# A change to a kernel

A Trainium2 kernel in raw Bass. Each change is traced through the code before it is run; then its result is given, and at the end why.

## The inputs

From the reference program:

~~~python
D_MODEL = 2048
BATCH = 1
SEQ = 1024
DEPTH = 1
DEC_BATCH = 8
DEC_SEQ = 16
PAST_LEN = 512
CHUNK = 64
Q_BLOCK = 128
EPS = 1e-6
D_CONV = D_MODEL // 2
CONV_WIDTH = 3
D_ATTN = D_MODEL - D_CONV
N_HEADS = 8
HEAD_DIM = D_ATTN // (2 * N_HEADS)
V_DIM = 2 * HEAD_DIM
D_PROJ = 3 * D_CONV + 3 * D_ATTN
SPLITS = (D_CONV, 2 * D_CONV, 3 * D_CONV, 3 * D_CONV + D_ATTN, 3 * D_CONV + 2 * D_ATTN)
N_GROUPS = 4
EXPERTS_PER_GROUP = 8
N_EXPERTS = N_GROUPS * EXPERTS_PER_GROUP
TOP_K = 2
D_EXPERT = 512
kernel_name = "hymba_conv_diffattn_hiermoe_stream_step"
_drawn_inputs = setup_inputs
def setup_inputs(seed: int = 0) -> dict:
    key = jax.random.key(seed)
    ks = jax.random.split(key, 24)
    nrm = lambda k, s, sc: jax.random.normal(k, s, jnp.float32) * sc
    L = DEPTH
    return {
        "x_prompt": nrm(ks[0], (BATCH, SEQ, D_MODEL), 1.0),
        "x_sample": nrm(ks[1], (DEC_BATCH, DEC_SEQ, D_MODEL), 1.0),
        "cache_k": nrm(ks[2], (L, DEC_BATCH, PAST_LEN, N_HEADS, 2, HEAD_DIM), 1.0),
        "cache_v": nrm(ks[3], (L, DEC_BATCH, PAST_LEN, N_HEADS, V_DIM), 1.0),
        "state_conv": nrm(ks[4], (L, DEC_BATCH, CONV_WIDTH - 1, D_CONV), 1.0),
        "norm_mix": 1.0 + nrm(ks[5], (L, D_MODEL), 0.02),
        "w_in": nrm(ks[6], (L, D_MODEL, D_PROJ), D_MODEL ** -0.5),
        "conv_w": nrm(ks[7], (L, CONV_WIDTH, D_CONV), CONV_WIDTH ** -0.5),
        "lambda_q1": nrm(ks[8], (L, HEAD_DIM), 0.1),
        "lambda_k1": nrm(ks[9], (L, HEAD_DIM), 0.1),
        "lambda_q2": nrm(ks[10], (L, HEAD_DIM), 0.1),
        "lambda_k2": nrm(ks[11], (L, HEAD_DIM), 0.1),
        "head_norm": 1.0 + nrm(ks[12], (L, V_DIM), 0.02),
        "w_out": nrm(ks[13], (L, D_MODEL, D_MODEL), D_MODEL ** -0.5),
        "norm_ffn": 1.0 + nrm(ks[14], (L, D_MODEL), 0.02),
        "w_router_group": nrm(ks[15], (L, D_MODEL, N_GROUPS), D_MODEL ** -0.5),
        "b_router_group": nrm(ks[16], (L, N_GROUPS), 0.01),
        "w_router_expert": nrm(ks[17], (L, D_MODEL, N_EXPERTS), D_MODEL ** -0.5),
        "b_router_expert": nrm(ks[18], (L, N_EXPERTS), 0.01),
        "w_expert_in": nrm(ks[19], (L, N_EXPERTS, D_MODEL, 2 * D_EXPERT), D_MODEL ** -0.5),
        "w_expert_out": nrm(ks[20], (L, N_EXPERTS, D_EXPERT, D_MODEL), D_EXPERT ** -0.5),
        "norm_final": 1.0 + nrm(ks[21], (D_MODEL,), 0.02),
    }
def setup_inputs(seed=0):
    import zlib
    import numpy as np
    out = dict(_drawn_inputs(seed))
    spreads = {}
    factors = {'lambda_k1': 6.625,
     'lambda_q2': 6.894,
     'head_norm': 9.5,
     'b_router_group': 15.372,
     'b_router_expert': 14.56,
     'norm_final': 7.59,
     'norm_ffn': 3.838}
    for name, (base, spread) in spreads.items():
        noise = np.random.default_rng([zlib.crc32(name.encode()), seed]).standard_normal(out[name].shape)
        drawn = base * np.exp(spread * noise) if base else spread * noise
        out[name] = __import__('jax').numpy.asarray(drawn.astype(out[name].dtype))
    for name, factor in factors.items():
        out[name] = (out[name] * factor).astype(out[name].dtype)
    return out
~~~

## The kernel

This version passes the check below. Parts that the changes do not touch are left out, as marked.

~~~python
from contextlib import ExitStack
import numpy as np
import concourse.bass as bass
from concourse import mybir
F32 = mybir.dt.float32
F32R = mybir.dt.float32r
I32 = mybir.dt.int32
U32 = mybir.dt.uint32
ALU = mybir.AluOpType
ACT = mybir.ActivationFunctionType
AX = mybir.AxisListType
ds = bass.ds
P = 128
D = 2048
PROMPT = 1024
STREAMS = 8
NEW = 16
PAST = 512
TOK = PROMPT + STREAMS * NEW
NT = TOK // P
KT = D // P
HALF = KT // 2
NB = 3
BLK = TOK // NB
DC = D // 2
CH = DC // P
HEADS = 8
DH = 64
VD = 128
# ... lines 30 to 35 left out
EXPERTS = GROUPS * PER
# ... lines 37 to 47 left out
class Ctx:
    def __init__(self, nc, io):
        self.nc, self.io, self.in_use = nc, io, []
        self.passed = nc.alloc_semaphore("passed")
    def sem(self, name):
        self.in_use.append(self.nc.alloc_semaphore(name))
        return self.in_use[-1]
# ... lines 55 to 58 left out
    def start_at_one(self, eng, *sems):
        for sem in sems:
            eng.sem_inc(sem, 1)
    def hold(self, eng):
        eng.sem_inc(self.passed, 1)
    def sems(self, name, n):
        return [self.sem(f"{name}{i}") for i in range(n)]
# ... lines 66 to 76 left out
    nc, io, sem = c.nc, c.io, c.sem
# ... lines 78 to 177 left out
def weight_chunks(c, tag, w_raw, w_hi, w_lo):
# ... lines 179 to 186 left out
    def split_chunk(pool, n):
        for half in range(2):
            part = slice(half * HALF, (half + 1) * HALF)
# ... lines 190 to 195 left out
    def products(pe, n, half, z, x_hi, x_lo):
        pe.wait_ge(split[half], n + 2)
        for b in range(NB):
            if half == 0:
                pe.wait_ge(z_kept[b], n + 1)
            cols = slice(b * BLK, (b + 1) * BLK)
# ... lines 202 to 213 left out
def phase_project(c, hT_hi, hT_lo):
    nc, io, sem = c.nc, c.io, c.sem
    NCONV = 3 * CH
    with ExitStack() as mem:
        def sb(name, shape, dt=F32):
            return mem.enter_context(nc.sbuf_tensor(name, shape, dt))
# ... lines 220 to 232 left out
        zeroed, step = sem("p_zeroed"), sem("p_conv_step")
# ... lines 234 to 240 left out
        with nc.Block() as block:
# ... lines 242 to 249 left out
            def _(pool):
                pool.memset(up[:, 0:2], 0.0).then_inc(zeroed, 1)
# ... lines 252 to 254 left out
            def _(pe):
                c.start_at_one(pe, *first_counts, e_stored, rows_stored, rows_ready)
                def turn_back(m):
                    pe.wait_ge(e_ready, m + 1 + 2 * CH)
# ... lines 259 to 273 left out
                pe.wait_ge(rows_ready, 2 * CH)
                turn_back(2 * CH - 1)
                pe.wait_ge(rows_ready, 2 * CH + 1)
# ... lines 277 to 280 left out
            def _(dve):
# ... lines 282 to 285 left out
                dve.wait_ge(zeroed, 1)
                with dve.Fori(0, CH) as t:
# ... lines 288 to 290 left out
                    dve.tensor_copy(us[:, :, 0:2], c.taps[:, ds(t, 1), 0:2 * STREAMS].rearrange(
                        "p a (s r) -> p (a s) r", s=STREAMS)).then_inc(step, 1)
                    dve.wait_ge(z_kept[2], t * 3 + 2)
                    for b in range(2):
                        dve.wait_ge(z_done[b], t * 3 + 3)
                        dve.tensor_tensor(up[:, 2 + b * BLK:2 + (b + 1) * BLK], z[:, b, 0:BLK],
                                          xs[:, b * BLK:(b + 1) * BLK], ALU.mult).then_inc(z_kept[b], 1)
                    dve.wait_ge(z_done[2], t * 3 + 3)
                    dve.tensor_tensor(up[:, 2 + 2 * BLK:2 + PROMPT], z[:, 2, 0:cut], xs[:, 2 * BLK:PROMPT],
                                      ALU.mult).then_inc(step, 1)
                    dve.tensor_tensor(us[:, :, es], z[:, 2, cut:BLK].rearrange("p (s r) -> p s r", s=STREAMS), ys,
                                      ALU.mult).then_inc(z_kept[2], 1)
                    dve.wait_ge(z_kept[2], t * 3 + 3)
                    dve.wait_ge(z_kept[1], t * 3 + 3)
                    dve.wait_ge(step, t * STEPS + 2)
                    dve.tensor_copy(tail[:, ds(t, 1), 0:2].rearrange("p a b -> p (a b)"), up[:, PROMPT:PROMPT + 2]).then_inc(step, 1)
                    dve.tensor_copy(tail[:, ds(t, 1), 2:2 + 2 * STREAMS].rearrange("p a (s r) -> p (a s) r", s=STREAMS),
                                    us[:, :, NEW:NEW + 2]).then_inc(step, 1)
                    def tap(j):
                        return c.taps[:, ds(t, 1), 2 * STREAMS + j:2 * STREAMS + j + 1].rearrange("p a b -> p (a b)")
                    dve.tensor_scalar(xs[:, 0:PROMPT], up[:, 0:PROMPT], tap(0), None, ALU.mult).then_inc(step, 1)
                    dve.tensor_scalar(ys, us[:, :, 0:NEW], tap(0), None, ALU.mult).then_inc(step, 1)
                    for j in (1, 2):
                        dve.wait_ge(step, t * STEPS + 4 + 2 * j)
                        dve.scalar_tensor_tensor(xs[:, 0:PROMPT], up[:, j:j + PROMPT], tap(j), xs[:, 0:PROMPT], ALU.mult,
                                                 ALU.add).then_inc(step, 1)
                        dve.scalar_tensor_tensor(ys, us[:, :, j:j + NEW], tap(j), ys, ALU.mult, ALU.add).then_inc(step, 1)
                    dve.wait_ge(step, t * STEPS + STEPS)
                    dve.wait_ge(e_stored, 16 * t + 1)
                    for b in range(NB):
                        dve.wait_ge(z_done[b], t * 3 + 4)
                        dve.tensor_tensor(e[:, b * BLK:(b + 1) * BLK], z[:, b, 0:BLK], xs[:, b * BLK:(b + 1) * BLK],
                                          ALU.mult).then_inc(z_kept[b], 1)
                    dve.wait_ge(z_kept[2], t * 3 + 4)
                    dve.sem_inc(e_ready, 1)
                with dve.Fori(0, CH) as t:
                    dve.wait_ge(e_stored, 16 * (t + CH) + 1)
                    for b in range(NB):
                        dve.wait_ge(z_done[b], t + NCONV + 2)
                        dve.tensor_scalar(e[:, b * BLK:(b + 1) * BLK], z[:, b, 0:BLK], SCALE, None, ALU.mult).then_inc(z_kept[b], 1)
                    dve.wait_ge(z_kept[2], t + NCONV + 2)
                    dve.sem_inc(e_ready, 1)
                def keep_rows(m):
                    dve.wait_ge(rows_stored, 16 * m + 1)
                    for b in range(NB):
                        dve.wait_ge(e_turned, NB * m + b + 1)
                        cp = dve.tensor_copy(rows[:, b * NB:(b + 1) * NB, :],
                                             tp[:, b, tr].rearrange("p (a q) -> p a q", a=NB))
                    cp.then_inc(rows_ready, 1)
# ... lines 340 to 346 left out
                keep_e(0, 16 * 2 * CH)
                with dve.Fori(1, CH + 1) as m:
                    keep_rows(m - 1)
                    keep_e(m, (m + 2 * CH) * 16)
                with dve.Fori(CH + 1, 2 * CH) as m:
                    keep_rows(m - 1)
                    keep_e(m, 16 * 3 * CH)
                keep_rows(2 * CH - 1)
                dve.wait_ge(tail_turned, 1)
                dve.tensor_copy(tail_rows[:].rearrange("p (a q) -> p a q", a=2), tp[0:2 + 2 * STREAMS, 0:2, :]).then_inc(tail_kept, 1)
            @block.scalar
            def _(act):
                with act.Fori(0, 2 * CH) as t:
                    act.wait_ge(e_ready, t + 1)
                    act.dma_start(io.chunks[ds(t, 1), :, :].rearrange("a p n -> (a p) n"), e[:]).then_inc(e_stored, 16)
                def store_rows(dram, m, done):
                    act.wait_ge(rows_ready, done + 2)
                    act.dma_start(dram.rearrange("(t p) n -> p t n", p=P)[:, :, ds(m * P, P)], rows[:]).then_inc(rows_stored, 16)
                with act.Fori(0, CH) as m:
                    act.wait_ge(e_ready, m + 2 * CH + 1)
                    act.dma_start(io.chunks[ds(m + 2 * CH, 1), :, :].rearrange("a p n -> (a p) n"), e[:]).then_inc(e_stored, 16)
                    store_rows(io.k_all, m, m)
                with act.Fori(0, CH) as m:
                    store_rows(io.v_all, m, m + CH)
                act.wait_ge(tail_kept, 1)
                act.dma_start(io.conv_all, tail_rows[:]).then_inc(tail_stored, 16)
                act.wait_ge(tail_stored, 16)
                act.wait_ge(rows_stored, 16 * 2 * CH + 1)
                act.wait_ge(e_stored, 16 * 3 * CH + 1)
def head_norm(dve, o, ssq, rstd, step, root_ready):
    dve.wait_ge(root_ready, 1)
    dve.reciprocal(rstd[:], ssq[:]).then_inc(step, 1)
    dve.wait_ge(step, 3)
    dve.tensor_tensor(o, o, rstd[:].unsqueeze(2).to_broadcast([P, HEADS, VD]), ALU.mult).then_inc(step, 1)
    dve.wait_ge(step, 4)
def norm_sums(dve, o, square, ssq, step):
    dve.tensor_tensor(square, o, o, ALU.mult).then_inc(step, 1)
    dve.wait_ge(step, 1)
    dve.tensor_reduce(ssq[:], square, AX.X, ALU.add).then_inc(step, 1)
# ... lines 386 to 599 stand in the diff
    with ExitStack() as mem:
        def sb(name, shape, dt=F32):
            return mem.enter_context(nc.sbuf_tensor(name, shape, dt))
        q = sb("a_q", [P, 2, PROMPT])
        k = sb("a_k", [P, 2, PROMPT])
        v = sb("a_v", [P, 2, QT, VD])
        pr = sb("a_pr", [P, 2, 2, PROMPT])
        at = sb("a_at", [P, 2, PROMPT])
        o = sb("a_o", [P, 2, QT, VD])
        nb, l, rl = (sb(f"a_{n}", [P, 2, 2]) for n in ("nb", "l", "rl"))
        cf = sb("a_cf", [P, 1])
        mask_q, mask_k = sb("a_mask_q", [P, P]), sb("a_mask_k", [P, P // 2])
        ssq, rstd = sb("a_ssq", [P, QT]), sb("a_rstd", [P, QT])
        a_raw = sb("a_raw", [P, TOK])
        square = a_raw[:, 0:QT * VD].rearrange("p (a b) -> p a b", a=QT)
        s_ps = mem.enter_context(nc.psum_tensor("a_s", [P, 2, PROMPT], F32))
        t_ps = mem.enter_context(nc.psum_tensor("a_t", [P, 2, 512], F32))
        o_ps = mem.enter_context(nc.psum_tensor("a_o_ps", [P, 2, 512], F32))
        head_loaded, head_used = c.sems("a_head_loaded", 2), c.sems("a_head_used", 2)
        scores_done, exp_done, bias_ready = c.sems("a_scores_done", 2), c.sems("a_exp_done", 2), c.sems("a_bias_ready", 2)
        step, mixed, mask_step = sem("a_step"), sem("a_mixed"), sem("a_mask_step")
        turned, t_kept = c.sems("a_turned", 2), c.sems("a_t_kept", 2)
        at_ready, pv_done, o_kept = sem("a_at_ready"), sem("a_pv_done"), sem("a_o_kept")
        sums_ready, root_ready, rstd_ready, scaled, normed = (sem(f"a_{n}") for n in ("sums_ready", "root_ready", "rstd_ready", "scaled", "normed"))
        squared, out_hi, out_done = sem("a_squared"), sem("a_out_hi"), sem("a_out_done")
        raw_loaded, split_hi, split_lo = sem("a_raw_loaded"), sem("a_split_hi"), sem("a_split_lo")
        so, so_square = (pr[:, slot, 1, :].rearrange("p (a b) -> p a b", a=HEADS) for slot in range(2))
        so_ssq, so_rstd = sb("a_so_ssq", [P, HEADS]), sb("a_so_rstd", [P, HEADS])
        so_loaded, so_step, so_root, so_normed, so_hi = (sem(f"a_so_{n}") for n in ("loaded", "step", "root", "normed", "hi"))
        STEPS = 2
        TURNS = {7: (0, 1), 0: (2,), 1: (3,), 2: (4,), 3: (5,), 4: (6, 7), 5: (8, 9), 6: (10, 11), "out": (12, 13),
                 "streams": (2, 3), "last out": (4, 5)}
# ... lines 632 to 637 left out
        def pair(body, eng):
            body(0, True)
            with eng.Fori(1, HEADS // 2) as it:
                body(it, False)
        with nc.Block() as block:
            @block.gpsimd
            def _(pool):
# ... lines 645 to 647 left out
                for m in range(2):
                    pool.memset(mask_q[m * DH:m * DH + 1, 0:P // 2], MASKED).then_inc(mask_step, 1)
                pool.wait_ge(mask_step, 4)
                with pool.Fori(0, HEADS // 2) as it:
                    for s in range(2):
                        h = 2 * it + s
                        pool.dma_start(a_raw[:], io.chunks[ds(h, 1), :, :].rearrange("a p n -> (a p) n")).then_inc(raw_loaded, 16)
                        pool.wait_ge(raw_loaded, 16 * (h + 1))
                        c.hold(pool)
                        hi = a_hi[:, ds(h, 1), :].rearrange("p a b -> p (a b)")
                        pool.tensor_copy(hi, a_raw[:]).then_inc(split_hi, 1)
                        pool.wait_ge(split_hi, h + 1)
                        pool.tensor_tensor(a_lo[:, ds(h, 1), :].rearrange("p a b -> p (a b)"), a_raw[:], hi, ALU.subtract).then_inc(split_lo, 1)
                        pool.wait_ge(o_kept, QT * (h + 1))
                        pool.wait_ge(split_lo, h + 2)
                        pool.tensor_tensor(square, o[:, s], o[:, s], ALU.mult).then_inc(squared, 1)
                        pool.wait_ge(rstd_ready, h + 1)
                        pool.tensor_tensor(o[:, s], o[:, s], rstd[:].unsqueeze(2).to_broadcast([P, QT, VD]), ALU.mult).then_inc(scaled, 1)
                        pool.wait_ge(scaled, h + 1)
                        pool.tensor_tensor(o[:, s], o[:, s], c.hn[:].unsqueeze(1).to_broadcast([P, QT, VD]), ALU.mult).then_inc(normed, 1)
            @block.sync
            def _(sp):
                with sp.Fori(0, HEADS // 2) as it:
                    for s in range(2):
# ... lines 672 to 674 left out
                        sp.dma_start(q[:, s, :], io.chunks[ds(h + CH, 1), :, 0:PROMPT].rearrange("a p n -> (a p) n")).then_inc(head_loaded[s], 16)
                        sp.dma_start(k[:, s, :], io.chunks[ds(h + 2 * CH, 1), :, 0:PROMPT].rearrange("a p n -> (a p) n")).then_inc(head_loaded[s], 16)
                        sp.dma_start(v[:, s, :, :], io.v_all[0:PROMPT, ds(h * VD, VD)].rearrange("(t p) e -> p t e", p=P)).then_inc(head_loaded[s], 16)
                sp.wait_ge(mixed, HEADS * QT)
                sp.dma_start(so, io.o_new.rearrange("p (a b) -> p a b", a=HEADS)).then_inc(so_loaded, 16)
            @block.tensor
            def _(pe):
                c.start_at_one(pe, *head_used, *exp_done, *t_kept, split_lo)
                def scores(s, i, g):
                    w = P * (i + 1)
                    for m in range(2):
                        part = slice(m * DH, (m + 1) * DH)
                        pe.wait_ge(exp_done[m], g + 1)
                        for b in range(0, P * (i + 1), 512):
                            e = min(b + 512, P * (i + 1))
                            mm = pe.matmul(s_ps[:, m, b:e], q[part, s, i * P:(i + 1) * P], k[part, s, b:e], start=True, stop=e < w)
                        mm = pe.matmul(s_ps[:, m, w - P // 2:w], mask_q[part, :], mask_k[part, :], start=False, stop=True)
                        mm.then_inc(scores_done[m], 1)
# ... lines 693 to 746 left out
            def _(dve):
                def bias(i, g):
                    for m in range(2):
                        dve.wait_ge(scores_done[m], g + 1)
                        dve.tensor_reduce(nb[:, i % 2, m:m + 1], s_ps[:, m, 0:P * (i + 1)], AX.X, ALU.max,
                                          negate=True).then_inc(bias_ready[m], 1)
                def mix(i, g, kept):
                    w, s = P * (i + 1), i % 2
                    if kept:
                        dve.wait_ge(o_kept, g - 1)
                    for m in range(2):
                        dve.wait_ge(exp_done[m], g + 2)
                    dve.reciprocal(rl[:, s, :], l[:, s, :]).then_inc(step, 1)
                    dve.wait_ge(step, STEPS * g + 1)
                    dve.tensor_scalar(cf[:], rl[:, s, 1:2], l[:, s, 0:1], c.neglam[:], ALU.mult, ALU.mult).then_inc(step, 1)
                    dve.wait_ge(step, STEPS * g + 2)
                    dve.scalar_tensor_tensor(pr[:, s, 0, 0:w], pr[:, s, 1, 0:w], cf[:], pr[:, s, 0, 0:w], ALU.mult, ALU.add).then_inc(mixed, 1)
# ... lines 764 to 774 left out
                def out_lo(h, turns=TURNS["out"]):
                    for n, at_turn in enumerate(turns):
                        bank, _ = bank_use(0, at_turn)
                        part = slice(n * 512, (n + 1) * 512)
# ... lines 779 to 808 left out
                for m, at_turn in enumerate(TURNS["streams"]):
                    bank, _ = bank_use(0, at_turn)
                    heads = slice(4 * m, 4 * m + 4)
# ... lines 812 to 866 left out
def phase_mix_out(c, a_hi, a_lo, o_hi, o_lo):
    nc, io, sem = c.nc, c.io, c.sem
    with ExitStack() as mem:
        def sb(name, shape, dt=F32):
            return mem.enter_context(nc.sbuf_tensor(name, shape, dt))
# ... lines 872 to 950 left out
def phase_route(c, raw, raw_loaded):
    nc, io, sem = c.nc, c.io, c.sem
    NP = TOPK * NT
    with ExitStack() as mem:
        def sb(name, shape, dt=F32):
            return mem.enter_context(nc.sbuf_tensor(name, shape, dt))
# ... lines 957 to 970 left out
        le, eq, oh1, oh2, both, carry, place = (sb(f"r_{n}", [P, NT, EXPERTS]) for n in ("le", "eq", "oh1", "oh2", "both", "carry", "place"))
# ... lines 972 to 986 left out
        consts, step, gaps_ready, exps_done = sem("r_consts"), sem("r_step"), sem("r_gaps_ready"), sem("r_exps_done")
# ... lines 988 to 1172 left out
def phase_experts(c, raw, raw_loaded):
    nc, io, sem = c.nc, c.io, c.sem
# ... lines 1175 to 1177 left out
    with ExitStack() as mem:
        def sb(name, shape, dt=F32):
            return mem.enter_context(nc.sbuf_tensor(name, shape, dt))
# ... lines 1181 to 1192 left out
        t_ps = mem.enter_context(nc.psum_tensor("e_t", [P, 2, 512], F32))
# ... lines 1194 to 1216 left out
        with nc.Block() as block:
            @block.sync
            def _(sp):
# ... lines 1220 to 1230 left out
                def body(g):
# ... lines 1232 to 1234 left out
                    nx = sp.value_load(c.group_expert[0:1, ds(g + 1, 1)], min_val=0, max_val=EXPERTS - 1)
# ... lines 1236 to 1242 left out
            def _(pool):
# ... lines 1244 to 1259 left out
                def body(g):
                    here, nx, nx2, nx3 = (pairs(pool, g + i) for i in range(4))
# ... lines 1262 to 1279 left out
            def _(pe):
# ... lines 1281 to 1295 left out
                def body(g):
                    here, nx, nx2 = (pairs(pe, g + i) for i in range(3))
# ... lines 1298 to 1360 left out
            def _(act):
# ... lines 1362 to 1377 left out
                def body(g):
                    here, nx, nx2 = (pairs(act, g + i) for i in range(3))
# ... lines 1380 to 1383 left out
                    def activate(n):
# ... lines 1385 to 1387 left out
                        for r in range(n):
                            act.wait_ge(a_turned, g + here + r + 1)
                            act.activation(aT_hi[:, r], bank(y_ps, r), ACT.Copy).then_inc(a_hi, 1)
# ... lines 1391 to 1405 left out
            def _(dve):
# ... lines 1407 to 1410 left out
                def keep_rows_lo(tile, r, quads):
                    for q in quads:
                        dve.wait_ge(x_hi, 4 * tile + q + 1)
                        dve.tensor_tensor(quad(xT_lo, r, q), bank(t_ps, q % 2), quad(xT_hi, r, q), ALU.subtract).then_inc(x_kept, 1)
# ... lines 1415 to 1427 left out
                def body(g):
                    here, nx, nx2 = (pairs(dve, g + i) for i in range(3))
                    for u in range(AHEAD, UN - 1):
                        split_lo(g, u)
                    def activate(n):
                        for r in range(n):
                            dve.wait_ge(silu_done, g + here + r + 1)
                            dve.tensor_tensor(act_rows[:, r, :], sg[:, r, :], gu_ps[:, 2 * r + 1, :], ALU.mult).then_inc(act_ready, 1)
# ... lines 1436 to 1452 left out
                    def keep(n):
                        for b in range(UOUT):
                            keep_y(dve, 1, g, here, n, b, lambda out, ps, w: dve.tensor_scalar(out, ps, w, None, ALU.mult))
                            split_lo(g + 1, b)
                    by_size(dve, here, nx, keep)
                groups(dve, count, body)
def phase_final(c):
    nc, io, sem = c.nc, c.io, c.sem
    with ExitStack() as mem:
        def sb(name, shape, dt=F32):
            return mem.enter_context(nc.sbuf_tensor(name, shape, dt))
# ... lines 1464 to 1466 left out
        loaded, stored = c.sems("f_loaded", SL), c.sems("f_stored", SL)
        g_loaded, step, summed = sem("f_g_loaded"), sem("f_step"), sem("f_summed")
        squared, root_done, rstd_done, ready = sem("f_squared"), sem("f_root_done"), sem("f_rstd_done"), sem("f_ready")
        with nc.Block() as block:
            @block.sync
            def _(sp):
                sp.dma_start(g[:], io.norm_final.to_broadcast([P, D])).then_inc(g_loaded, 16)
                with sp.Fori(0, NT // SL) as i:
                    for s in range(SL):
# ... lines 1476 to 1479 left out
                        sp.dma_start(r1[:, s, :], io.expert_rows[ds(t * P + TOK, P), :]).then_inc(loaded[s], 16)
            @block.vector
            def _(dve):
                def add(s, i, t):
                    dve.wait_ge(loaded[s], 48 * (i + 1))
                    dve.tensor_tensor(r0[:, s, :], r0[:, s, :], r1[:, s, :], ALU.add).then_inc(step, 1)
                    dve.wait_ge(step, t + 1)
                    dve.tensor_tensor(x[:, s, :], x[:, s, :], r0[:, s, :], ALU.add).then_inc(summed, 1)
                def scale(s, t):
                    dve.wait_ge(root_done, t + 1)
                    dve.reciprocal(rstd[:, s:s + 1], ssq[:, s:s + 1]).then_inc(rstd_done, 1)
                    dve.wait_ge(rstd_done, t + 1)
                    dve.scalar_tensor_tensor(x[:, s, :], x[:, s, :], rstd[:, s:s + 1], g[:], ALU.mult, ALU.mult).then_inc(ready, 1)
                dve.wait_ge(g_loaded, 16)
                add(0, 0, 0)
                with dve.Fori(0, NT // SL - 1) as i:
# ... lines 1496 to 1505 left out
            def _(act):
                c.start_at_one(act, *stored)
                with act.Fori(0, NT // SL) as i:
                    for s in range(SL):
# ... lines 1510 to 1513 left out
                        act.activation(ssq[:, s:s + 1], ssq[:, s:s + 1], ACT.Sqrt, bias=c.eps[:], scale=1.0 / D).then_inc(root_done, 1)
# ... lines 1515 to 1518 left out
class Dram:
    def __init__(self, x, cache_k, cache_v, small, norm_mix, w_in, lam, head_norm, w_out, norm_ffn, w_router, b_router,
                 w_ei, w_eo, norm_final, y_all, k_all, v_all, conv_all):
        self.x, self.cache_k, self.cache_v, self.small = x, cache_k, cache_v, small
        self.norm_mix, self.w_in, self.lam, self.head_norm, self.w_out = norm_mix, w_in, lam, head_norm, w_out
        self.norm_ffn, self.w_router, self.b_router, self.w_ei, self.w_eo = norm_ffn, w_router, b_router, w_ei, w_eo
        self.norm_final, self.y_all, self.k_all, self.v_all, self.conv_all = norm_final, y_all, k_all, v_all, conv_all
def build(nc, io):
    io.chunks = nc.dram_tensor("chunks", (3 * CH, P, TOK), F32).ap()
    io.o_new = nc.dram_tensor("o_new", (STREAMS * NEW, DC), F32).ap()
    io.x1 = nc.dram_tensor("x1", (TOK, D), F32).ap()
    io.h2 = nc.dram_tensor("h2", (TOK, D), F32).ap()
    io.slots = nc.dram_tensor("slots", (SLOT_GROUPS * GROUP, 4), I32).ap()
    io.expert_rows = nc.dram_tensor("expert_rows", (TOPK * TOK, D), F32).ap()
    with ExitStack() as stack:
        c = Ctx(nc, io)
        def sb(name, shape, dt=F32):
            return stack.enter_context(nc.sbuf_tensor(name, shape, dt))
        c.ident = sb("ident", [P, P])
        c.eps = sb("eps", [P, 1])
        c.taps = sb("taps", [P, CH, 2 * STREAMS + 3])
        c.neglam = sb("neglam", [P, 1])
        c.hn = sb("hn", [P, VD])
        c.group_expert = sb("group_expert", [1, SLOT_GROUPS], I32)
        c.group_count = sb("group_count", [1, 1], I32)
        c.group_pairs = sb("group_pairs", [1, SLOT_GROUPS], I32)
        with ExitStack() as mem:
            hT_hi = mem.enter_context(nc.sbuf_tensor("hT_hi", [P, KT, TOK], F32R))
            hT_lo = mem.enter_context(nc.sbuf_tensor("hT_lo", [P, KT, TOK], F32R))
            phase_norm(c, hT_hi, hT_lo)
            phase_project(c, hT_hi, hT_lo)
# ... lines 1550 to 1557 stand in the diff
        c.clear_semaphores()
        with ExitStack() as mem:
            raw = mem.enter_context(nc.sbuf_tensor("expert_raw", [P, RAW, D], F32))
            raw_loaded = c.sems("raw_loaded", RAW)
            phase_route(c, raw, raw_loaded)
            phase_experts(c, raw, raw_loaded)
        phase_final(c)
def kernel(x_prompt, x_sample, cache_k, cache_v, state_conv, norm_mix, w_in, conv_w, lambda_q1, lambda_k1, lambda_q2,
           lambda_k2, head_norm, w_out, norm_ffn, w_router_group, b_router_group, w_router_expert, b_router_expert,
           w_expert_in, w_expert_out, norm_final):
    import concourse.bacc as bacc
    from concourse.bass_utils import run_bass_kernel_spmd
    a = np.asarray
    arrays = dict(
        x=np.concatenate([a(x_prompt)[0], a(x_sample).reshape(STREAMS * NEW, D)]),
        cache_k=a(cache_k).reshape(STREAMS, PAST, DC),
        cache_v=a(cache_v).reshape(STREAMS, PAST, DC),
        small=np.concatenate([a(state_conv).reshape(2 * STREAMS, DC), a(conv_w).reshape(3, DC)]),
        norm_mix=a(norm_mix).reshape(1, D),
        w_in=a(w_in)[0],
        lam=np.concatenate([a(v).reshape(1, DH) for v in (lambda_q1, lambda_k1, lambda_q2, lambda_k2)], axis=1),
        head_norm=a(head_norm).reshape(1, VD),
        w_out=a(w_out)[0],
        norm_ffn=a(norm_ffn).reshape(1, D),
        w_router=np.concatenate([a(w_router_group)[0], a(w_router_expert)[0]], axis=1),
        b_router=np.concatenate([a(b_router_group), a(b_router_expert)], axis=1),
# ... lines 1584 to 1592 left out
    outs = dict(y_all=(TOK, D), k_all=(TOK, DC), v_all=(TOK, DC), conv_all=(2 + 2 * STREAMS, DC))
# ... lines 1594 to 1598 left out
    return (
        y[:PROMPT].reshape(1, PROMPT, D), y[PROMPT:].reshape(STREAMS, NEW, D),
        k[:PROMPT].reshape(1, 1, PROMPT, HEADS, 2, DH), v[:PROMPT].reshape(1, 1, PROMPT, HEADS, VD),
        conv[:2].reshape(1, 1, 2, DC),
        k[PROMPT:].reshape(1, STREAMS, NEW, HEADS, 2, DH), v[PROMPT:].reshape(1, STREAMS, NEW, HEADS, VD),
        conv[2:].reshape(1, STREAMS, 2, DC),
    )
~~~

## The check

Each version is built for the chip and then run in the instruction-level simulator with its race detector on. The run must end, and the outputs must be finite and agree with the reference within bounds. A version can fail by a data race, a semaphore race, a deadlock, NaN or inf, wrong values, a read of memory that it has not written, or a refusal by the build. The simulator fills memory that was never written with NaN and refuses most reads of bytes that still belong to an earlier tile. The race detector takes semaphore waits and drains, with what follows from them, as order. Queue order serves between TensorE's matmuls and transposes, except in the row-tile case below; on another engine it does not order a compute instruction's write after an earlier compute instruction's read, whatever the distance. It also counts as data races, when nothing orders them, two engines on one PSUM bank and 32-partition quadrant, reads included; two matmuls from different row tiles of one tiling mode into one bank and quadrant; and two Pool instructions in which different Q7 cores both read or both write the same 16 partitions, the cores being counted from each operand's start partition. A wait on an engine's compute instruction covers its earlier compute instructions. Most reads of SBUF or PSUM bytes last written under another tensor's name are refused, padding included.

## Change 1, to the kernel above

~~~diff
--- before.py
+++ after.py
@@ -386,214 +386,209 @@
 def phase_decode(c):
     nc, io, sem = c.nc, c.io, c.sem
     HG = 4
+    G = HEADS // HG
     KEYS = PAST + NEW
     PT = PAST // P
+    W = 2 * NEW
     with ExitStack() as mem:
         def sb(name, shape, dt=F32):
             return mem.enter_context(nc.sbuf_tensor(name, shape, dt))
         k = sb("d_k", [P, 2, PT, DC])
         v = sb("d_v", [P, 2, PT, DC])
-        vn = sb("d_vn", [NEW, 2, DC])
-        kT = sb("d_kT", [P, 2, HEADS, KEYS])
+        vn = sb("d_vn", [P, 2, DC])
+        kT = sb("d_kT", [P, 2, HEADS, PAST])
+        kn = sb("d_kn", [P, HEADS, P])
         qs = sb("d_q", [P, HEADS, P])
-        qx = sb("d_qx", [P, HEADS, P])
-        pr = sb("d_pr", [P, 2, KEYS])
-        mixer, mixl = sb("d_mixer", [P, HG * NEW]), sb("d_mixl", [P, 2, HG * NEW])
-        at = sb("d_at", [P, PT + 1, HG * NEW])
-        orow = sb("d_orow", [NEW, DC])
-        nb, l, rl = (sb(f"d_{n}", [P, 2]) for n in ("nb", "l", "rl"))
+        qx = sb("d_qx", [P, STREAMS, HEADS, W])
+        pr = sb("d_pr", [P, G, KEYS])
+        mixer, mixl = sb("d_mixer", [P, HG * NEW]), sb("d_mixl", [P, G, HG * NEW])
+        at = sb("d_at", [P, PT + 1, HG, W])
+        orow = sb("d_orow", [P, 2, G, VD])
+        nb, l, rl = (sb(f"d_{n}", [P, G]) for n in ("nb", "l", "rl"))
         t_ps = mem.enter_context(nc.psum_tensor("d_t", [P, 2, 512], F32))
-        s_ps = mem.enter_context(nc.psum_tensor("d_s", [P, 2, 1024], F32))
+        s_ps = mem.enter_context(nc.psum_tensor("d_s", [P, G, 1024], F32))
         at_ps = mem.enter_context(nc.psum_tensor("d_at_ps", [P, 512], F32))
         o_ps = mem.enter_context(nc.psum_tensor("d_o_ps", [P, 512], F32))
-        k_loaded, v_loaded, kn_loaded = (c.sems(f"d_{n}_loaded", 2) for n in ("k", "v", "kn"))
-        q_loaded = sem("d_q_loaded")
+        k_loaded, v_loaded, o_stored = (c.sems(f"d_{n}", 2) for n in ("k_loaded", "v_loaded", "o_stored"))
+        q_loaded, kn_loaded = sem("d_q_loaded"), sem("d_kn_loaded")
+        zeroed, qx_ready, mixer_step = sem("d_zeroed"), sem("d_qx_ready"), sem("d_mixer_step")
         k_turned, kT_ready = sem("d_k_turned"), c.sems("d_kT_ready", 2)
-        qx_zeroed, qx_ready, mixer_step = sem("d_qx_zeroed"), sem("d_qx_ready"), sem("d_mixer_step")
-        scores_done, step, exp_done, mixl_ready = sem("d_scores_done"), sem("d_step"), sem("d_exp_done"), sem("d_mixl_ready")
-        at_done, at_kept, o_done, o_kept, o_stored = sem("d_at_done"), sem("d_at_kept"), sem("d_o_done"), sem("d_o_kept"), sem("d_o_stored")
-        bias_ready = sem("d_bias_ready")
-        G = HEADS // HG
-        def by_stream(eng, stream):
-            with eng.Fori(0, STREAMS // 2 - 1) as i:
-                for s in range(2):
-                    stream(i, s, True)
-            stream(STREAMS // 2 - 1, 0, True)
-            stream(STREAMS // 2 - 1, 1, False)
+        scores_done, bias_ready, exp_done = sem("d_scores_done"), sem("d_bias_ready"), sem("d_exp_done")
+        rl_ready, mixl_ready = sem("d_rl_ready"), sem("d_mixl_ready")
+        at_done, at_kept, o_done, o_kept = sem("d_at_done"), sem("d_at_kept"), sem("d_o_done"), sem("d_o_kept")
+        last = STREAMS - 1
         with nc.Block() as block:
             @block.sync
             def _(sp):
+                def load_keys(b):
+                    if b >= 2:
+                        sp.wait_ge(k_turned, HEADS * (b - 1))
+                    sp.dma_start(k[:, b % 2], io.cache_k[b].rearrange("(t p) n -> p t n", p=P)).then_inc(k_loaded[b % 2], 16)
+                def load_values(b):
+                    if b >= 2:
+                        sp.wait_ge(o_done, G * (b - 1))
+                    sp.dma_start(v[:, b % 2], io.cache_v[b].rearrange("(t p) n -> p t n", p=P)).then_inc(v_loaded[b % 2], 16)
+                    if b == 0:
+                        sp.wait_ge(zeroed, 3)
+                    sp.dma_start(vn[0:NEW, b % 2, :], io.v_all[PROMPT + b * NEW:PROMPT + (b + 1) * NEW, :]).then_inc(v_loaded[b % 2], 16)
+                load_keys(0)
                 sp.dma_start(qs[:], io.chunks[CH:2 * CH, :, PROMPT:TOK].rearrange("h p n -> p h n")).then_inc(q_loaded, 16)
-                def load_keys(b, s):
-                    sp.dma_start(k[:, s], io.cache_k[ds(b, 1), :, :].rearrange("a (t p) n -> p (a t) n", p=P)).then_inc(k_loaded[s], 16)
-                def load_new_keys(b, s):
-                    sp.dma_start(kT[:, s, :, PAST:KEYS], io.chunks[2 * CH:3 * CH, :, ds(b * NEW + PROMPT, NEW)].rearrange(
-                        "h p n -> p h n")).then_inc(kn_loaded[s], 16)
-                def load_values(b, s):
-                    sp.dma_start(v[:, s], io.cache_v[ds(b, 1), :, :].rearrange("a (t p) n -> p (a t) n", p=P)).then_inc(v_loaded[s], 16)
-                    sp.dma_start(vn[:, s, :], io.v_all[ds(b * NEW + PROMPT, NEW), :]).then_inc(v_loaded[s], 16)
-                for b in range(2):
-                    load_keys(b, b)
-                    load_new_keys(b, b)
-                    load_values(b, b)
-                with sp.Fori(1, STREAMS // 2) as i:
-                    for s in range(2):
-                        b = 2 * i + s
-                        sp.wait_ge(k_turned, HEADS * (b - 1) + 1)
-                        load_keys(b, s)
-                        sp.wait_ge(scores_done, G * (b - 1) + 1)
-                        load_new_keys(b, s)
-                        sp.wait_ge(o_done, G * (b - 1) + 1)
-                        load_values(b, s)
-                sp.wait_ge(o_stored, 16 * STREAMS + 1)
+                sp.dma_start(kn[:], io.chunks[2 * CH:3 * CH, :, PROMPT:TOK].rearrange("h p n -> p h n")).then_inc(kn_loaded, 16)
+                load_keys(1)
+                load_values(0)
+                load_values(1)
+                for b in range(2, STREAMS):
+                    load_keys(b)
+                    load_values(b)
             @block.gpsimd
             def _(pool):
-                pool.memset(qx[:], 0.0).then_inc(qx_zeroed, 1)
+                pool.memset(qx[:], 0.0).then_inc(zeroed, 1)
+                pool.memset(vn[:], 0.0).then_inc(zeroed, 1)
+                pool.memset(at[:], 0.0).then_inc(zeroed, 1)
+                for b in range(STREAMS):
+                    pool.wait_ge(o_kept, G * (b + 1))
+                    for j in range(HG):
+                        pool.dma_start(io.o_new[b * NEW:(b + 1) * NEW, :].rearrange("q (g j e) -> j q g e", g=G, j=HG)[j],
+                                       orow[W * j:W * j + NEW, b % 2, :, :]).then_inc(o_stored[b % 2], 16)
+                for s in range(2):
+                    pool.wait_ge(o_stored[s], 16 * HG * (STREAMS // 2))
             @block.tensor
             def _(pe):
-                c.start_at_one(pe, k_turned, scores_done, o_done, *kT_ready, exp_done, at_kept, o_kept, at_done, o_stored)
-                def turn_keys(i, s, heads):
-                    b = 2 * i + s
+                def turn_keys(b, heads):
                     for h in heads:
                         if h == 0:
-                            pe.wait_ge(k_loaded[s], 16 * (i + 1))
-                        pe.wait_ge(kT_ready[h % 2], b * (HEADS // 2) + h // 2 + 1)
+                            pe.wait_ge(k_loaded[b % 2], 16 * (b // 2 + 1))
+                        if b * HEADS + h >= 2:
+                            pe.wait_ge(kT_ready[h % 2], b * (HEADS // 2) + h // 2)
                         for t in range(PT):
-                            mm = pe.transpose(t_ps[:, h % 2, t * P:(t + 1) * P], k[:, s, t, h * VD:(h + 1) * VD], c.ident[:])
+                            mm = pe.transpose(t_ps[:, h % 2, t * P:(t + 1) * P], k[:, b % 2, t, h * VD:(h + 1) * VD], c.ident[:])
                         mm.then_inc(k_turned, 1)
-                def scores(b, s, hg):
-                    pe.wait_ge(qx_ready, b * G + hg + 1)
-                    for lo, hi in ((0, PAST), (PAST, KEYS)):
-                        for j in range(HG):
-                            h = hg * HG + j
-                            mm = pe.matmul(s_ps[:, hg, lo:hi], qx[:, h, :], kT[:, s, h, lo:hi], start=(j == 0), stop=(j == HG - 1))
+                def scores(b, hg):
+                    if b > 0:
+                        pe.wait_ge(exp_done, (b - 1) * G + hg + 1)
+                    for j in range(HG):
+                        h = hg * HG + j
+                        pe.matmul(s_ps[W * j:W * (j + 1), hg, 0:PAST], qx[:, b, h, :], kT[:, b % 2, h, :], start=True, stop=True)
+                    for j in range(HG):
+                        h = hg * HG + j
+                        mm = pe.matmul(s_ps[W * j:W * (j + 1), hg, PAST:KEYS], qx[:, b, h, :], kn[:, h, b * NEW:(b + 1) * NEW],
+                                       start=True, stop=True)
                     mm.then_inc(scores_done, 1)
                 def mix(b, hg):
-                    pe.wait_ge(mixl_ready, b * G + hg + 1)
-                    pe.wait_ge(at_kept, b * G + hg + 1)
+                    n = b * G + hg
+                    pe.wait_ge(mixl_ready, n + 1)
+                    if n > 0:
+                        pe.wait_ge(at_kept, n)
                     for t in range(PT + 1):
                         w = min(P, KEYS - t * P)
                         mm = pe.matmul(at_ps[0:w, t * HG * NEW:(t + 1) * HG * NEW], pr[:, hg, t * P:t * P + w], mixl[:, hg, :],
                                        start=True, stop=True)
                     mm.then_inc(at_done, 1)
-                def values(b, i, s, hg):
-                    pe.wait_ge(at_kept, b * G + hg + 2)
-                    pe.wait_ge(o_kept, b * G + hg + 1)
+                def values(b, hg):
+                    n = b * G + hg
+                    pe.wait_ge(at_kept, n + 1)
+                    if n > 0:
+                        pe.wait_ge(o_kept, n)
                     if hg == 0:
-                        pe.wait_ge(v_loaded[s], 32 * (i + 1))
-                    for j in range(HG):
-                        cols = slice((hg * HG + j) * VD, (hg * HG + j + 1) * VD)
-                        for t in range(PT + 1):
-                            w = min(P, KEYS - t * P)
-                            rhs = v[:, s, t, cols] if t < PT else vn[:, s, cols]
-                            mm = pe.matmul(o_ps[0:NEW, j * VD:(j + 1) * VD], at[0:w, t, j * NEW:(j + 1) * NEW], rhs,
-                                           start=(t == 0), stop=(t == PT))
+                        pe.wait_ge(v_loaded[b % 2], 32 * (b // 2 + 1))
+                    for t in range(PT + 1):
+                        for j in range(HG):
+                            cols = slice((hg * HG + j) * VD, (hg * HG + j + 1) * VD)
+                            rhs = v[:, b % 2, t, cols] if t < PT else vn[:, b % 2, cols]
+                            mm = pe.matmul(o_ps[W * j:W * (j + 1), 0:VD], at[:, t, j, :], rhs, start=(t == 0), stop=(t == PT))
                     mm.then_inc(o_done, 1)
-                def stream(i, s, more):
-                    b = 2 * i + s
-                    nx = (i + s, 1 - s)
-                    pe.wait_ge(exp_done, b * G + 1)
+                turn_keys(0, range(HEADS))
+                pe.wait_ge(qx_ready, 2)
+                pe.wait_ge(kn_loaded, 16)
+                for b in range(STREAMS):
                     for part in range(2):
-                        pe.wait_ge(kT_ready[part], (b + 1) * (HEADS // 2) + 1)
-                    pe.wait_ge(kn_loaded[s], 16 * (i + 1))
-                    scores(b, s, 0)
-                    scores(b, s, 1)
-                    if more:
-                        turn_keys(*nx, range(0, 4))
+                        pe.wait_ge(kT_ready[part], (b + 1) * (HEADS // 2))
+                    scores(b, 0)
+                    scores(b, 1)
+                    if b < last:
+                        turn_keys(b + 1, range(0, 4))
                     mix(b, 0)
-                    if more:
-                        turn_keys(*nx, range(4, 6))
-                    values(b, i, s, 0)
+                    if b < last:
+                        turn_keys(b + 1, range(4, 6))
+                    values(b, 0)
                     mix(b, 1)
-                    if more:
-                        turn_keys(*nx, range(6, 8))
-                    values(b, i, s, 1)
-                turn_keys(0, 0, range(HEADS))
-                by_stream(pe, stream)
+                    if b < last:
+                        turn_keys(b + 1, range(6, 8))
+                    values(b, 1)
             @block.vector
             def _(dve):
+                def keep_keys(b, heads):
+                    for h in heads:
+                        dve.wait_ge(k_turned, b * HEADS + h + 1)
+                        dve.tensor_copy(kT[:, b % 2, h, :], t_ps[:, 1, :]).then_inc(kT_ready[1], 1)
+                def bias(b, hg):
+                    dve.wait_ge(scores_done, b * G + hg + 1)
+                    dve.tensor_reduce(nb[:, hg:hg + 1], s_ps[:, hg, 0:KEYS], AX.X, ALU.max, negate=True).then_inc(bias_ready, 1)
+                def over_sum(b, hg):
+                    n = b * G + hg
+                    dve.wait_ge(exp_done, n + 1)
+                    dve.reciprocal(rl[:, hg:hg + 1], l[:, hg:hg + 1]).then_inc(rl_ready, 1)
+                    dve.wait_ge(rl_ready, n + 1)
+                    dve.tensor_scalar(mixl[:, hg, :], mixer[:], rl[:, hg:hg + 1], None, ALU.mult).then_inc(mixl_ready, 1)
+                def keep_mixed(b, hg):
+                    dve.wait_ge(at_done, b * G + hg + 1)
+                    w = PT * HG * NEW
+                    dve.tensor_copy(at[:, 0:PT, :, 0:NEW], at_ps[:, 0:w].rearrange("p (t j q) -> p t j q", t=PT, j=HG))
+                    dve.tensor_copy(at[0:NEW, PT, :, 0:NEW], at_ps[0:NEW, w:w + HG * NEW].rearrange(
+                        "p (j q) -> p j q", j=HG)).then_inc(at_kept, 1)
                 idv = c.ident[:].rearrange("p (h m q) -> p h m q", h=HG, m=2)
                 mv = mixer[:].rearrange("p (h q) -> p h q", h=HG)
                 dve.tensor_scalar(mv, idv[:, :, 1, :], c.neglam[:], None, ALU.mult).then_inc(mixer_step, 1)
                 dve.wait_ge(mixer_step, 1)
                 dve.tensor_tensor(mv, mv, idv[:, :, 0, :], ALU.add).then_inc(mixer_step, 1)
                 dve.wait_ge(mixer_step, 2)
-                dve.wait_ge(qx_zeroed, 1)
+                dve.wait_ge(zeroed, 3)
                 dve.wait_ge(q_loaded, 16)
-                def spread_queries(b):
-                    dve.wait_ge(scores_done, b * G + 1)
-                    for h in range(HEADS):
-                        for m in range(2):
-                            part, col = slice(m * DH, (m + 1) * DH), (2 * (h % HG) + m) * NEW
-                            cp = dve.tensor_copy(qx[part, h, col:col + NEW], qs[part, h, ds(b * NEW, NEW)])
-                        if h % HG == HG - 1:
-                            cp.then_inc(qx_ready, 1)
-                def keep_keys(b, s, heads):
-                    for h in heads:
-                        dve.wait_ge(k_turned, b * HEADS + h + 2)
-                        dve.tensor_copy(kT[:, s, h, 0:PAST], t_ps[:, 1, :]).then_inc(kT_ready[1], 1)
-                def bias(b, hg):
-                    dve.wait_ge(scores_done, b * G + hg + 2)
-                    dve.tensor_reduce(nb[:, hg:hg + 1], s_ps[:, hg, 0:KEYS], AX.X, ALU.max, negate=True).then_inc(bias_ready, 1)
-                def over_sum(b, hg):
-                    n = b * G + hg
-                    dve.wait_ge(exp_done, n + 2)
-                    dve.reciprocal(rl[:, hg:hg + 1], l[:, hg:hg + 1]).then_inc(step, 1)
-                    dve.wait_ge(step, n + 1)
-                    dve.tensor_scalar(mixl[:, hg, :], mixer[:], rl[:, hg:hg + 1], None, ALU.mult).then_inc(mixl_ready, 1)
-                def keep_mixed(b, hg):
-                    dve.wait_ge(at_done, b * G + hg + 2)
-                    w = PT * HG * NEW
-                    dve.tensor_copy(at[:, 0:PT, :].rearrange("p a b -> p (a b)"), at_ps[:, 0:w])
-                    dve.tensor_copy(at[0:NEW, PT, :], at_ps[0:NEW, w:w + HG * NEW]).then_inc(at_kept, 1)
-                def stream(i, s, more):
-                    b, nx = 2 * i + s, 1 - s
+                for m in range(2):
+                    part = slice(m * DH, (m + 1) * DH)
+                    dve.tensor_copy(qx[part, :, :, m * NEW:(m + 1) * NEW],
+                                    qs[part, :, :].rearrange("p h (b q) -> p b h q", b=STREAMS)).then_inc(qx_ready, 1)
+                keep_keys(0, range(1, HEADS, 2))
+                for b in range(STREAMS):
                     bias(b, 0)
                     bias(b, 1)
                     over_sum(b, 0)
-                    if more:
-                        keep_keys(b + 1, nx, (1, 3))
+                    if b < last:
+                        keep_keys(b + 1, (1, 3))
                     over_sum(b, 1)
                     keep_mixed(b, 0)
-                    if more:
-                        spread_queries(b + 1)
-                        keep_keys(b + 1, nx, (5,))
+                    if b < last:
+                        keep_keys(b + 1, (5,))
                     keep_mixed(b, 1)
-                    if more:
-                        keep_keys(b + 1, nx, (7,))
-                spread_queries(0)
-                keep_keys(0, 0, range(1, HEADS, 2))
-                by_stream(dve, stream)
+                    if b < last:
+                        keep_keys(b + 1, (7,))
             @block.scalar
             def _(act):
-                def keep_keys(b, s, heads):
+                def keep_keys(b, heads):
                     for h in heads:
-                        act.wait_ge(k_turned, b * HEADS + h + 2)
-                        act.activation(kT[:, s, h, 0:PAST], t_ps[:, 0, :], ACT.Copy).then_inc(kT_ready[0], 1)
+                        act.wait_ge(k_turned, b * HEADS + h + 1)
+                        act.activation(kT[:, b % 2, h, :], t_ps[:, 0, :], ACT.Copy).then_inc(kT_ready[0], 1)
                 def exps(b, hg):
                     act.wait_ge(bias_ready, b * G + hg + 1)
-                    act.wait_ge(at_done, b * G + 1)
+                    if b > 0:
+                        act.wait_ge(at_done, (b - 1) * G + hg + 1)
                     act.activation(pr[:, hg, :], s_ps[:, hg, 0:KEYS], ACT.Exp, bias=nb[:, hg:hg + 1],
                                    accum_out=l[:, hg:hg + 1]).then_inc(exp_done, 1)
                 def keep_rows(b, hg):
-                    act.wait_ge(o_done, b * G + hg + 2)
-                    if hg == 0:
-                        act.wait_ge(o_stored, 16 * b + 1)
-                    act.activation(orow[:, hg * 512:(hg + 1) * 512], o_ps[0:NEW, :], ACT.Copy).then_inc(o_kept, 1)
-                def stream(i, s, more):
-                    b, nx = 2 * i + s, 1 - s
+                    act.wait_ge(o_done, b * G + hg + 1)
+                    if hg == 0 and b >= 2:
+                        act.wait_ge(o_stored[b % 2], 16 * HG * (b // 2))
+                    act.activation(orow[:, b % 2, hg, :], o_ps[:, 0:VD], ACT.Copy).then_inc(o_kept, 1)
+                keep_keys(0, range(0, HEADS, 2))
+                for b in range(STREAMS):
                     exps(b, 0)
                     exps(b, 1)
-                    if more:
-                        keep_keys(b + 1, nx, (0, 2, 4))
+                    if b < last:
+                        keep_keys(b + 1, (0, 2, 4))
                     keep_rows(b, 0)
-                    if more:
-                        keep_keys(b + 1, nx, (6,))
+                    if b < last:
+                        keep_keys(b + 1, (6,))
                     keep_rows(b, 1)
-                    act.wait_ge(o_kept, G * (b + 1) + 1)
-                    act.dma_start(io.o_new[ds(b * NEW, NEW), :], orow[:]).then_inc(o_stored, 16)
-                keep_keys(0, 0, range(0, HEADS, 2))
-                by_stream(act, stream)
 def phase_attend(c, a_hi, a_lo, o_hi, o_lo):
     nc, io, sem = c.nc, c.io, c.sem
     QT = PROMPT // P
@@ -1550,8 +1545,8 @@
         with ExitStack() as mem:
             def cat(name):
                 return mem.enter_context(nc.sbuf_tensor(name, [P, CH, TOK], F32R))
+            phase_decode(c)
             o_hi, o_lo = cat("o_hi"), cat("o_lo")
-            phase_decode(c)
             a_hi, a_lo = cat("a_hi"), cat("a_lo")
             phase_attend(c, a_hi, a_lo, o_hi, o_lo)
             phase_mix_out(c, a_hi, a_lo, o_hi, o_lo)
~~~

### Trace

1. The diff, hunk by hunk.
- Allocation: `vn` becomes [128,2,1024]; `kT` drops to 512 keys; new `kn` [128,8,128]; `qx` becomes [128,8,8,32]; `at` [128,5,4,32]; `orow` [128,2,2,128]. PSUM shapes stay (G=2). `o_stored` becomes two semaphores; `zeroed`, `rl_ready` are new; `start_at_one` is removed.
- SP: unrolled loads, one `kn` load, a wait on `zeroed`.
- Pool: three memsets, the `o_new` stores.
- PE: scores and values use 32-partition column tiles; counts start at 0.
- DVE: all queries are spread once; `at` is written strided.
- ACT: `orow` slot `b % 2`; the store is removed.
- build: `phase_decode` runs before `o_hi`, `o_lo` are allocated.

2. Space. Per partition: k 32768, v 32768, vn 8192, kT 32768, kn 4096, qs 4096, qx 8192, pr 4224, at 2560, orow 2048, mixer and mixl 768: about 130 KiB, and `o_hi`/`o_lo` no longer coexist. PSUM: 2+4+1+1 = 8 banks. Both fit. The phase-closing lines are left out.

3. SP slots. `load_keys(2)` overwrites slot 0 after `k_turned >= 8`, all transposes of stream 0; b=7 waits for 48, streams 0 to 5. That wait follows PE's `k_loaded[0] >= 16`, so the next increment is ordered. `load_values(2)` waits `o_done >= 2`; b=7 waits 12, stream 5 finished. PE waits the full `32*(b//2+1)`. The `vn` memset precedes both first `vn` loads through `sp.wait_ge(zeroed, 3)`, which SP executes in `load_values(0)`, before `load_values(1)` issues. Can SP deadlock? `load_values(2)` needs values(0,1), which follows `turn_keys(1, ...)`, whose keys were issued earlier. No cycle.

4. Key transposes. Use number of bank `h % 2` is `4b + h//2`; the wait `kT_ready[h % 2] >= 4b + h//2` covers every earlier copy out of that bank (b=0,h=2: 1; b=1,h=0: 4; b=7,h=7: 31). Copiers wait `k_turned >= 8b+h+1`; ACT uses bank 0, DVE bank 1. Does the copy into `kT[:, b%2]` overtake scores(b-2)? The transposes of b are issued on PE after scores(b-1), and the check states a wait on a compute instruction covers the engine's earlier compute instructions. Scores wait `kT_ready >= 4(b+1)` on both parts, so kT is complete.

5. Scores. Output partitions 32j..32j+31, lhsT `qx[:, b, h, :]` [128,32], rhs [128,512]. The Trainium skill ("TensorE: Matmul & The Clock Gate") states the output's start partition, 0/32/64/96, gives the column tile. K=128, so one row tile. hg=0: columns 0:512 in the first bank, 512:528 in the next; each matmul is a single group. `qx` is zeroed, then DVE waits `zeroed >= 3` and `q_loaded >= 16`, writes map m to partitions 64m.. and columns 16m..; PE waits `qx_ready >= 2` and `kn_loaded >= 16`. Output partition is 32j+16m+q, matching `idv`'s `(h m q)`. `kn[:, h, b*16:(b+1)*16]` picks stream b.

6. s_ps reuse. scores(b,hg) waits `exp_done >= 2(b-1)+hg+1`, that is exps(b-1,hg) (b=1,hg=0: 1; b=7,hg=1: 14). That exp waited on `bias_ready`, so DVE's reduce is covered too. DVE bias(b,1) reads hg=1's banks while ACT reads hg=0's: different banks.

7. Small buffers. `nb[:, hg]` rewrite: bias(b) ← scores_done(b,hg) ← exp_done(b-1,hg). `pr`, `l` rewrite: exps waits `at_done >= 2(b-1)+hg+1`, mix(b-1,hg), which waited `mixl_ready`, after the reciprocal that read `l`. `rl` and `mixl` rewrite in over_sum(b,hg): ← exp_done(b,hg) ← at_done(b-1,hg) ← mixl_ready(b-1,hg). This also closes DVE's own read-then-write on `rl`.

8. at_ps. mix(n) waits `at_kept >= n`; the increment rides on the second copy and covers the first. keep_mixed(n) waits `at_done >= n+1`.

9. `at` rewrite: does keep_mixed(n+1) overwrite what values(n) reads? PE order is mix(b,0), values(b,0), mix(b,1), values(b,1), mix(b+1,0). mix(n+1) always follows values(n), so `at_done >= n+2` covers it. values(n) waits `at_kept >= n+1`. The memset of `at` is behind DVE's `zeroed >= 3`. Columns 16:32 of each j and partitions 16.. of tile PT stay zero; `vn` rows 16.. are zero, so the K=128 product has no NaN. The source split `(t j q)` = 4·4·16 = 256 matches mixl's `(h q)` columns.

10. Interleaved accumulation in `o_ps`. Order is t outer, j inner, four groups in one bank, each with `start=(t == 0)`. Does j=1's start clear j=0's bits? The Trainium skill ("PSUM — Partial Sum Buffer") states the zero region is the bank times the quadrants written, and groups in different quadrants are independent. M=32 at partition 32j touches only quadrant j. The sums survive. All 128 partitions of columns 0:128 are written, so ACT's read of `o_ps[:, 0:VD]` is defined. values(n) waits `o_kept >= n`; keep_rows waits `o_done >= n+1`.

11. Stores. Pool waits `o_kept >= 2(b+1)`, then four DMAs: source partitions 32j..32j+15, [16,2,128]; destination `(g j e)` gives head 4g+j, shape q,g,e. Disjoint destinations. ACT rewrites slot `b%2` after `o_stored >= 64*(b//2)` (b=2: 64; b=7: 192), the full count of four DMAs. Could later increments meet it? Stream b's stores need `o_kept >= 2(b+1)`, which comes after that ACT wait; hg=1 follows in ACT's sequence behind the same wait. The final waits of 256 cover all stores. The three memsets touch different tensors, each starting at partition 0; `zeroed` is only waited at 3.

12. Cross-engine cycle, trip b. PE turn(b+1, 0..3): h=2 needs ACT's copy of h=0, issued after exps(b,1), which needs bias(b,1), first on DVE: fine. h=3 needs DVE's h=1, after over_sum(b,0), needing exps(b,0): fine. DVE keeps 1, 3, then over_sum(b,1), keep_mixed(b,0) ← mix(b,0). ACT keep h=4 ← PE after mix(b,0); h=4 needs ACT h=2, h=5 needs DVE h=3, both done. values(b,0) needs keep_mixed(b,0) and keep_rows(b-1,1). mix(b,1) follows; h=6 needs ACT h=4, h=7 needs DVE h=5, kept before keep_mixed(b,1). ACT keep_rows(b,0), h=6; values(b,1) needs both keep_mixed(b,1) and keep_rows(b,0): available. DVE h=7 follows. exps(b+1,1) needs mix(b,1): done. The last trip drops the transposes on all three engines alike.

13. Operand forms. The `qx` copy has three free dims on both sides, within the 4-D layout, and one SBUF input starting at 0 or 64. The PSUM copies write fp32 SBUF.

14. Weighing. No count disagrees and no reuse was found unordered. The riskiest new access is the four interleaved groups in the `o_ps` bank, closed by `o_ps[W * j:W * (j + 1), 0:VD]` keeping each in its own quadrant; next is the `at` rewrite, closed by `dve.wait_ge(at_done, b * G + hg + 1)` with PE order. The forecast is a pass.

Verdict before the run: it passes the check (chance of passing: 80 in 100).

### Result

The version passed the check. It also gave the right result on a Trainium2 chip.

## Why change 1 passed

A near version failed with a data race:

~~~text
PsumBankConflict: PSUM bank conflict (core 0): PE WRITE(d_o_ps) and the earlier Activation READ(d_o_ps) both use PSUM bank 7, partitions 0-31, and nothing orders them: the earlier instruction is Activation instruction #106 and engine PE is only synchronized with Activation instructions through #105.
Prior Instruction I-2906 : ACT Activation wait:S[d_o_done]>=1 out=[dt.float32@d_orow_set:[[512, 128], [1, 128]]] in=[dt.float32@d_o_ps_set:[[512, 128], [1, 128]], 0, 1, 0] func=ActivationFunctionType.Copy  update:S[d_o_kept]++1
[cut]
~~~

From that version to this one:

~~~diff
--- before.py
+++ after.py
@@ -409,5 +409,5 @@
         s_ps = mem.enter_context(nc.psum_tensor("d_s", [P, G, 1024], F32))
         at_ps = mem.enter_context(nc.psum_tensor("d_at_ps", [P, 512], F32))
-        o_ps = mem.enter_context(nc.psum_tensor("d_o_ps", [P, 4, VD], F32))
+        o_ps = mem.enter_context(nc.psum_tensor("d_o_ps", [P, 512], F32))
         k_loaded, v_loaded, o_stored = (c.sems(f"d_{n}", 2) for n in ("k_loaded", "v_loaded", "o_stored"))
         q_loaded, kn_loaded = sem("d_q_loaded"), sem("d_kn_loaded")
@@ -488,6 +488,6 @@
                     n = b * G + hg
                     pe.wait_ge(at_kept, n + 1)
-                    if n >= 2:
-                        pe.wait_ge(o_kept, n - 1)
+                    if n > 0:
+                        pe.wait_ge(o_kept, n)
                     if hg == 0:
                         pe.wait_ge(v_loaded[b % 2], 32 * (b // 2 + 1))
@@ -496,5 +496,5 @@
                             cols = slice((hg * HG + j) * VD, (hg * HG + j + 1) * VD)
                             rhs = v[:, b % 2, t, cols] if t < PT else vn[:, b % 2, cols]
-                            mm = pe.matmul(o_ps[W * j:W * (j + 1), hg, :], at[:, t, j, :], rhs, start=(t == 0), stop=(t == PT))
+                            mm = pe.matmul(o_ps[W * j:W * (j + 1), 0:VD], at[:, t, j, :], rhs, start=(t == 0), stop=(t == PT))
                     mm.then_inc(o_done, 1)
                 turn_keys(0, range(HEADS))
@@ -579,5 +579,5 @@
                     if hg == 0 and b >= 2:
                         act.wait_ge(o_stored[b % 2], 16 * HG * (b // 2))
-                    act.activation(orow[:, b % 2, hg, :], o_ps[:, hg, :], ACT.Copy).then_inc(o_kept, 1)
+                    act.activation(orow[:, b % 2, hg, :], o_ps[:, 0:VD], ACT.Copy).then_inc(o_kept, 1)
                 keep_keys(0, range(0, HEADS, 2))
                 for b in range(STREAMS):
~~~

The tightest place is the single `o_ps` bank. `d_o_ps` is [P, 512] fp32, 2 KiB per partition, one bank. `values` writes it from TensorE on all four quadrants, and `keep_rows` reads it from ScalarE. The rule comes from the check and from the Trainium skill ("PSUM — Partial Sum Buffer"): two engines on one bank and quadrant collide even at different columns, so the guard must cover the bank.

`if n > 0: pe.wait_ge(o_kept, n)` keeps it right. `o_kept` rises once per `keep_rows` copy, so values(n) starts only after all n earlier copies out of the bank are complete.

The near version declared `o_ps` as [P, 4, VD], 4·128·4 = 2048 bytes, still one bank. It used `o_ps[..., hg, :]` as a double buffer with `if n >= 2: pe.wait_ge(o_kept, n - 1)`. At n = 1 there is no wait. The message names the read: I-2906 waits `d_o_done >= 1`, so it is keep_rows(0,0), on bank 7, partitions 0-31. The TensorE write is not named; it is likely values(0,1) at j = 0, into columns 128:256. Message and skill page agree. The near version on a chip: not run; the page reports a collision error and wrong reads for such a pair.

The trace in hindsight. Step 10 decided it: it closed the `o_ps` reuse with `values(n) waits o_kept >= n`, the line the near version weakened, and placed the four interleaved groups in separate quadrants. It did not state that this wait must guard the whole bank, and step 14 ranked the accumulation groups and the `at` rewrite above it. Step 2 noted that the phase-closing lines are left out and did not rest on them. The pass settles that the build accepts the 32-partition column tiles and the strided `qx` copy of steps 5 and 13, and the right result on the chip supports the quadrant argument of step 10 for these inputs.

To carry over. When a PSUM tensor is split by columns to double-buffer a matmul output against its evacuation, add up its bytes per partition. Slices inside one 2 KiB bank on the same quadrants are one buffer, so the next matmul must wait for the latest copy out, not the one before it.
